# A change to a kernel

A Trainium2 kernel in Tile for eight cores. Each change is traced through the code before it is run; then its result is given, and at the end why.

## The inputs

From the reference program:

~~~python
D_MODEL = 1024
BATCH = 1
SEQ = 512
DEPTH = 2
GRID_W = 64
CHUNK = 128
EPS = 1e-6
MIX_WIDTH = D_MODEL
RET_HEADS = 8
RET_DH = (MIX_WIDTH // 2) // RET_HEADS
RET_WIDTH = RET_HEADS * RET_DH
ROPE_BASE = 10000.0
NA_HEADS = 8
NA_DH = (MIX_WIDTH // 2) // NA_HEADS
NA_WIDTH = NA_HEADS * NA_DH
NA_WIN_R = 8
NA_WIN_C = 16
NA_QBLK = 16
AB_IN_DIM = 4 * RET_WIDTH + 3 * NA_WIDTH
SSD_INNER = 2 * D_MODEL
SSD_HEADDIM = 64
SSD_HEADS = SSD_INNER // SSD_HEADDIM
SSD_GROUPS = 4
SSD_HPG = SSD_HEADS // SSD_GROUPS
SSD_STATE = 128
SSD_CONV = 5
SSD_XBC = SSD_INNER + 2 * SSD_GROUPS * SSD_STATE
SSD_IN_DIM = SSD_INNER + SSD_XBC + 2 * SSD_HEADS
FFN_DIM = 2816
FFN_CONV = 3
N_EVEN = (DEPTH + 1) // 2
N_ODD = DEPTH // 2
kernel_name = 'hybrid_retention_natten_ssd_encoder'
~~~

The reference program's inputs, by name, type and shape, before any split over the cores:

~~~text
x: bfloat16 [1, 512, 1024]
norm_mix_pre: bfloat16 [2, 1024]
norm_mix_post: bfloat16 [2, 1024]
norm_ffn_pre: bfloat16 [2, 1024]
norm_ffn_post: bfloat16 [2, 1024]
ab_w_in: bfloat16 [1, 1024, 3584]
ab_ret_decay_logit: bfloat16 [1, 2, 8]
ab_ret_gn_g: bfloat16 [1, 512]
ab_na_rpb: bfloat16 [1, 8, 15, 31]
ab_w_out: bfloat16 [1, 1024, 1024]
c_w_in: bfloat16 [1, 1024, 5184]
c_conv_w: bfloat16 [1, 5, 3072]
c_conv_b: bfloat16 [1, 3072]
c_dt_bias: bfloat16 [1, 2, 32]
c_a_log: bfloat16 [1, 2, 32]
c_d_skip: bfloat16 [1, 32]
c_norm_g: bfloat16 [1, 2048]
c_w_out: bfloat16 [1, 2048, 1024]
ffn_w_up: bfloat16 [2, 1024, 5632]
ffn_conv_w: bfloat16 [2, 3, 5632]
ffn_conv_b: bfloat16 [2, 5632]
ffn_w_down: bfloat16 [2, 2816, 1024]
~~~

## The kernel

This version passes the check below. Parts that the changes do not touch are left out, as marked.

~~~python
import math
import numpy as np
import ml_dtypes
import concourse.bass as bass
from concourse import mybir
BF = mybir.dt.bfloat16
F32 = mybir.dt.float32
I32 = mybir.dt.int32
AF = mybir.ActivationFunctionType
ALU = mybir.AluOpType
AX = mybir.AxisListType
G = [list(range(8))]
ALL = ("core_a", "core_b", "hbm")
EPS = 1e-6
S = 512
D = 1024
FT = [(0, 128), (128, 128), (256, 96)]
NEG = -1e30
LN8 = math.log(8.0)
def input_shard_spec():
    return {
        "ab_ret_decay_logit": (None, None, ALL),
        "ab_ret_gn_g": (None, ALL),
        "ab_na_rpb": (None, ALL, None, None),
        "c_dt_bias": (None, None, ALL),
        "c_a_log": (None, None, ALL),
        "c_d_skip": (None, ALL),
        "c_norm_g": (None, ALL),
        "c_w_out": (None, ALL, None),
        "ffn_w_down": (None, ALL, None),
    }
# ... lines 32 to 71 left out
def kernel(tc, ins, outs):
# ... lines 73 to 76 left out
    V, A, P, T, SY = nc.vector, nc.scalar, nc.gpsimd, nc.tensor, nc.sync
    cst = {k: nc.inline_tensor(v, name="k_" + k) for k, v in _consts().items()}
    def bc(ap, n):
        return ap.unsqueeze(len(ap.shape)).broadcast_to(list(ap.shape) + [n])
    def hd(ap):
        return ap.rearrange("p (h d) -> p h d", h=4)
    from contextlib import ExitStack
    with ExitStack() as es:
# ... lines 85 to 87 left out
        def sb(shape, dt, name, tag=None, bufs=1):
            if tag is None:
                return pool_[0].tile(shape, dt, name=name)
            return wp.tile(shape, dt, name=name, tag=tag, bufs=bufs)
        def mm(shape=None, dt=F32):
            return pp.tile(shape or [128, 512], dt, name="mm", tag="mm", bufs=5)
        def aux(shape=None, dt=F32):
            return pp.tile(shape or [128, 512], dt, name="aux", tag="aux", bufs=3)
        evn = [0]
        def evac(o, i):
            evn[0] += 1
            if evn[0] % 2:
                A.copy(o, i)
            else:
                V.tensor_copy(o, i)
        def gather(dst, src, stream, pat):
            with tc.collective(replica_groups=G, shared_outs=[dst], sems=1, stream=stream) as cc:
                (rs,) = cc.sems
                inc = cc.remote_dma_broadcast_einops(dst, src, remote_sem=rs, repeat=pat)
                cc.wait_inc(rs, inc, acquire=[dst])
        m0es = ExitStack()
        m0 = m0es.enter_context(tc.sbuf_pool(name="m0", bufs=1))
        def sm0(shape, dt, name):
            return m0.tile(shape, dt, name=name)
# ... lines 112 to 114 left out
        V.memset(epst[:, 1:2], 4 * EPS)
        A.activation(out=actd[:, 0:1], in_=epst[0:1, 0:1], func=AF.Exp)
        zr = sm0([1, 48], BF, "zr")
        V.memset(zr[:], 0.0)
        scr = nc.dram_tensor("rpb_pad", [1, 512], BF)
        P.dma_start(out=scr[:, 0:16], in_=zr[:, 0:16])
        P.dma_start(out=scr[:, 481:512], in_=zr[:, 0:31])
        P.dma_start(out=scr[:, 16:481], in_=ins["ab_na_rpb"][0, :, :, :].rearrange("a b c -> a (b c)"))
        t2 = sm0([16, 15, 48], BF, "t2")
        sa = scr[:, :]
        P.dma_start(out=t2[:], in_=bass.AP(tensor=sa.tensor, offset=sa.offset, ap=[[1, 16], [31, 15], [1, 48]]))
# ... lines 126 to 128 left out
        SY.dma_start(out=pack[:], in_=cst["pack"][:])
        ident = pack[:, 0:128]
        perm = pack[0:64, 128:192]
        x = ins["x"]
# ... lines 133 to 145 left out
        def lw(dst, sec):
            SY.dma_start(out=dst, in_=w_in[0].rearrange("(k p) (s c) -> p k s c", p=128, s=7)[:, :, sec, :][:, :, bass.ds(pid * 64, 64)])
# ... lines 148 to 167 left out
        def load_up(l):
            for kk in range(2):
                for h in range(2):
                    SY.dma_start(out=wu[l][:, 4 * kk:4 * kk + 4, h],
                                 in_=ins["ffn_w_up"][l].rearrange("(k p) c -> p k c", p=128)[:, 4 * kk:4 * kk + 4, bass.ds(pid * 352 + 2816 * h, 352)])
        def load_down(l):
            SY.dma_start(out=wd[l][:, 0:2, :], in_=ins["ffn_w_down"][l, 0:256, :].rearrange("(k p) c -> p k c", p=128))
            SY.dma_start(out=wd[l][0:96, 2, :], in_=ins["ffn_w_down"][l, 256:352, :])
# ... lines 176 to 182 left out
        wz = sb([128, 8, 264], BF, "wz")
        wx = sb([128, 8, 512], BF, "wx")
        SY.dma_start(out=wz[:, :, 0:256], in_=cw[:, :, bass.ds(pid * 256, 256)])
        SY.dma_start(out=wz[:, :, 256:260], in_=cw[:, :, bass.ds(pid * 4 + 5120, 4)])
        SY.dma_start(out=wz[:, :, 260:264], in_=cw[:, :, bass.ds(pid * 4 + 5152, 4)])
        SY.dma_start(out=wx[:, :, 0:256], in_=cw[:, :, bass.ds(pid * 256 + 2048, 256)])
        SY.dma_start(out=wx[:, :, 256:384], in_=cw[:, :, bass.ds(grp * 128 + 4096, 128)])
        SY.dma_start(out=wx[:, :, 384:512], in_=cw[:, :, bass.ds(grp * 128 + 4608, 128)])
        r2 = sb([8, 512], BF, "r2")
        P.memset(r2[:], 0.0)
# ... lines 193 to 208 left out
        load_down(1)
        def rstd_of(o, ss, scale, eps=0):
            A.activation(out=o, in_=ss, func=AF.Sqrt, scale=scale, bias=epst[0:o.shape[0], eps:eps + 1])
            V.reciprocal(o, o)
        junk = sm0([128, 512], BF, "junk")
# ... lines 214 to 219 left out
        V.scalar_tensor_tensor(out=dlf[:, 2:4], in0=dlf[:, 0:2], scalar=-1.0, in1=dlf[:, 0:2], op0=ALU.mult, op1=ALU.min)
        A.activation(out=dlf[:, 2:4], in_=dlf[:, 2:4], func=AF.Exp)
        A.activation(out=dlf[:, 2:4], in_=dlf[:, 2:4], func=AF.Ln, bias=1.0)
        lg = sm0([128, 2], F32, "lg")
        V.scalar_tensor_tensor(out=lg[:], in0=dlf[:, 0:2], scalar=0.0, in1=dlf[:, 2:4], op0=ALU.min, op1=ALU.subtract)
        V.tensor_scalar(out=lg[:, 1:2], in0=lg[:, 1:2], scalar1=-1.0, scalar2=None, op0=ALU.mult)
        A.activation(out=actd[:, 1:2], in_=dlf[0:1, 2:3], func=AF.Sqrt, scale=0.0, bias=1.0)
        ssx = sm0([128, 4], F32, "ssx")
        rx = sm0([128, 4], F32, "rx")
# ... lines 229 to 231 left out
        for t in range(4):
            if t % 2 == 1:
                V.scalar_tensor_tensor(out=sqj[:, 1], in0=xn[:, t], scalar=1.0, in1=xn[:, t], op0=ALU.mult, op1=ALU.mult, accum_out=ssx[:, t:t + 1])
            else:
                A.activation(out=sqj[:, 0], in_=xn[:, t], func=AF.Square, accum_out=ssx[:, t:t + 1])
        for t2_ in range(2):
            rstd_of(rx[:, 2 * t2_:2 * t2_ + 2], ssx[:, 2 * t2_:2 * t2_ + 2], 1.0 / D)
            for t in (2 * t2_, 2 * t2_ + 1):
                V.tensor_scalar(out=hn[:, t], in0=xn[:, t], scalar1=rx[:, t:t + 1], scalar2=None, op0=ALU.mult)
        gt = sb([128, 8, 8], F32, "gt")
        gp = aux([128, 8, 8], BF)
        for k in range(8):
            T.transpose(gp[:, k], r3[:, 128 * k:128 * k + 128], ident[0:8, 0:8])
        V.tensor_copy(gt[:], gp[:])
        for k in range(8):
            tp = mm([128, S], BF)
            for t in range(4):
                T.transpose(tp[:, 128 * t:128 * t + 128], hn[:, t, 128 * k:128 * k + 128], ident)
            if k % 2:
                V.tensor_scalar(out=hT[:, k], in0=tp[:], scalar1=gt[:, k, 0:1], scalar2=None, op0=ALU.mult)
            else:
                A.activation(out=hT[:, k], in_=tp[:], func=AF.Copy, scale=gt[:, k, 0:1])
        dist = sm0([128, 896], F32, "dist")
        P.iota(dist[:], [[1, 896]], base=-384, channel_multiplier=-1, allow_small_or_imprecise_dtypes=True)
# ... lines 256 to 258 left out
        V.tensor_tensor(out=dm1[:, 0], in0=dm1[:, 0], in1=dm1[:, 1], op=ALU.min)
        dmat = sm0([128, 896], F32, "dmat")
        ln8 = sb([128, 1], F32, "ln8")
        P.memset(ln8[:], -LN8)
        A.activation(out=dmat[:], in_=dm1[:, 0], func=AF.Exp, bias=ln8[:])
        nab = sm0([128, 3, 256], BF, "nab")
        for pat, w0 in enumerate((0, -8, -16)):
# ... lines 266 to 280 left out
        for nm, src in (("q", aT), ("k", bT)):
            sw = aux([64, S])
            T.matmul(sw[:], perm, src[0:64, :], start=True, stop=True)
            c1 = sm0([64, S], BF, "rc" + nm)
            V.tensor_tensor(out=c1[:], in0=src[0:64, :], in1=rope[:, 0], op=ALU.mult)
            s1 = sm0([64, S], BF, "rs" + nm)
# ... lines 287 to 296 left out
        for hb in range(2):
            ps = mm([128, 2, 256])
            for i in range(2):
                b = 2 * hb + i
                T.matmul(ps[:, i].rearrange("p (a b) -> p a b", a=8), aT[64:128, 128 * b:128 * b + 128], bv[64:128, :, K0[b]:K0[b] + 32], start=True, stop=False)
                T.matmul(ps[:, i], ident, nab[:, (0, 1, 1, 2)[b]], start=False, stop=True)
            V.tensor_reduce(out=mx[:, 2 * hb:2 * hb + 2], in_=ps[:], axis=AX.X, op=ALU.max)
            V.tensor_scalar(out=mx[:, 2 * hb:2 * hb + 2], in0=mx[:, 2 * hb:2 * hb + 2], scalar1=-0.125, scalar2=None, op0=ALU.mult)
            for i in range(2):
                b = 2 * hb + i
                A.activation(out=pr[:, b], in_=ps[:, i], func=AF.Exp, scale=0.125, bias=mx[:, b:b + 1], accum_out=sm[:, b:b + 1])
        rv = sm0([128, 4, 64], BF, "rv")
        gs = sm0([128, 4, 64], F32, "gs")
# ... lines 310 to 314 left out
        V.tensor_reduce(out=rvm[:], in_=pV[:, :, 0:64], axis=AX.X, op=ALU.add)
        V.tensor_scalar(out=rvm[:], in0=rvm[:], scalar1=1.0 / 64, scalar2=None, op0=ALU.mult)
        V.tensor_tensor(out=rv[:], in0=pV[:, :, 0:64], in1=bc(rvm[:], 64), op=ALU.subtract)
        th = sm0([128, 4, 64], F32, "th")
        A.activation(out=th[:], in_=pV[:, :, 64:128], func=AF.Tanh, scale=0.5)
        V.scalar_tensor_tensor(out=th[:], in0=th[:], scalar=1.0, in1=pV[:, :, 64:128], op0=ALU.add, op1=ALU.mult)
        gh = sm0([128, 64], F32, "gh")
        P.tensor_copy(gh[:], gng[:])
        P.tensor_tensor(out=gs[:], in0=th[:], in1=gh[:].unsqueeze(1).broadcast_to([128, 4, 64]), op=ALU.mult)
# ... lines 324 to 331 left out
        for w in range(8):
            T.transpose(pW[:, w], nvw[:, w // 2, 4 * (w % 2):4 * (w % 2) + 4].rearrange("p a b -> p (a b)"), ident[0:64, 0:64])
        A.copy(vw[:], pW[:])
        yT = sb([128, S], BF, "yT")
# ... lines 336 to 345 left out
        for b in range(4):
            for hf in range(2):
                T.transpose(pTs[:, 2 * b + hf], pr[:, b, 128 * hf:128 * hf + 128], ident)
        prT = sm0([128, 8, 128], BF, "prT")
        A.copy(prT[:], pTs[:])
# ... lines 351 to 356 left out
        for b in range(4):
            A.activation(out=no[:, b], in_=pO[:, b], func=AF.Copy, scale=sm[:, b:b + 1])
        pT = mm([128, S], BF)
        for b in range(4):
            T.transpose(pT[64:128, :].rearrange("p (r c) -> p r c", c=64)[:, :, 16 * b:16 * b + 16], no[:, b], ident)
        A.activation(out=actd[:, 2:3], in_=no[0:1, 3, 0:1], func=AF.Sqrt, scale=0.0, bias=1.0)
        sq = sm0([128, 4, 64], F32, "sq")
        var = sm0([128, 4], F32, "var")
        yc = sm0([128, 4, 64], F32, "yc")
        A.activation(out=sq[:], in_=pY[:], func=AF.Square)
        V.tensor_tensor(out=yc[:], in0=pY[:], in1=gs[:], op=ALU.mult)
        V.tensor_reduce(out=var[:], in_=sq[:], axis=AX.X, op=ALU.add)
        rstd_of(var[:], var[:], 4.0 / 64, 1)
        yr = sm0([128, 4, 64], BF, "yr")
        V.tensor_tensor(out=yr[:], in0=yc[:], in1=bc(var[:], 64), op=ALU.mult)
        A.copy(yT[64:128], pT[64:128])
        pR = mm([64, S], BF)
        for j in range(4):
            T.transpose(pR[:, 128 * j:128 * j + 128], yr[:, j], ident)
        V.tensor_copy(yT[0:64], pR[:])
        xp = aux([128, 8, 66], BF)
        for k in range(8):
            T.transpose(xp[:, k, 0:65], xo[:, 128 * k:128 * k + 128], ident[0:65, 0:65])
        xr = [sb([128, 8, 33], F32, "xrA"), sb([128, 8, 32], F32, "xrB")]
        V.tensor_copy(xr[0][:], xp[:, :, 0:33])
        V.tensor_copy(xr[1][:], xp[:, :, 33:65])
        ones = sb([128, 128], BF, "ones")
        P.memset(ones[:], 1.0)
        ft1 = sb([128, 2, 3, 8], F32, "ft1")
        fp = aux([128, 2, 3, 8], BF)
        for h in range(2):
            for i, (o, n) in enumerate(FT):
                T.transpose(fp[0:n, h, i], r1[:, h, o:o + n], ident[0:8, 0:8])
        for i, (o, n) in enumerate(FT):
            V.tensor_copy(ft1[0:n, :, i], fp[0:n, :, i])
        wuf = [wu[l][:].rearrange("p k a b -> p k (a b)") for l in range(2)]
        for k in range(8):
            P.tensor_scalar(out=wuf[0][:, k], in0=wuf[0][:, k], scalar1=gt[:, k, 4:5], scalar2=1.0, op0=ALU.mult, op1=ALU.mult)
        dg = sb([128, 2, 3, 3, 128], BF, "dg")
        for i, (o, n) in enumerate(FT):
            for tap in range(3):
                P.tensor_scalar(out=dg[0:n, 0, i, tap, 0:n], in0=ident[0:n, 0:n], scalar1=ft1[0:n, 0, i, tap:tap + 1], scalar2=1.0, op0=ALU.mult, op1=ALU.mult)
        m0es.close()
        ones32 = sb([128, 128], F32, "ones32")
        P.memset(ones32[:], 1.0)
        ident32 = sb([128, 128], F32, "ident32")
        P.tensor_copy(ident32[:], ident)
        tri = sb([128, 128], F32, "tri")
        P.memset(tri[:], 1.0)
        P.affine_select(out=tri[:], in_=tri[:], pattern=[[1, 128]], compare_op=ALU.is_ge, fill=0.0, base=0, channel_multiplier=-1)
        smask = sb([128, 2, S], BF, "smask")
        P.memset(smask[:], 0.0)
        P.affine_select(out=smask[:, 0], in_=smask[:, 0], pattern=[[0, 4], [1, 128]], compare_op=ALU.is_ge, fill=NEG, base=0, channel_multiplier=-1)
        P.affine_select(out=smask[:, 1], in_=smask[:, 1], pattern=[[0, 4], [-1, 128]], compare_op=ALU.is_gt, fill=NEG, base=0, channel_multiplier=1)
        ET = mybir.EngineType
        es.enter_context(tc.manual_schedule(engines={ET.PE, ET.Activation, ET.DVE}))
        fill = []
        def filler(n):
            for _ in range(min(n, len(fill))):
                fill.pop(0)()
        def warm(ps, n):
            w_ = min(256, ps.shape[-1])
            for _ in range(n):
                T.matmul(ps[:, 0:w_], ident, wo0[:, 0:w_], start=True, stop=True)
        def act_table(func, dep):
            A.activation(out=actd[:, 3:4], in_=dep, func=func, scale=0.0, bias=1.0)
        def outproj(idx, hf, kparts, khalo=None, pre=None):
            w = 33 if khalo else 32
            src = sb([128, 8, 8, w], BF, f"s{idx}{hf}", f"s{hf}", 1)
            dst = sb([128, 8, 8, w], BF, f"d{idx}{hf}", f"d{hf}", 1)
            for g in range(2):
# ... lines 428 to 435 left out
                def go(q, j, ns):
                    for n in ns:
                        lf, r = kparts[n]
                        T.matmul(pss[q][:, j], lf(4 * g + 2 * q + j), r, start=n == 0, stop=n == last)
                if g == 0 and last:
                    go(0, 0, range(last))
                    go(1, 0, range(last))
                    for q in range(2):
                        go(q, 0, (last,))
                        go(q, 1, range(last + 1))
                else:
                    for q in range(2):
                        for j in range(2):
# ... lines 449 to 459 left out
        class Receive:
            def __init__(self, idx, hf, dw, gpost, final=False, newton=False):
                self.idx, self.hf, self.gpost, self.final, self.newton = idx, hf, gpost, final, newton
                self.dst, self.w = dw
                self.n = f"{idx}{hf}"
            def sums(self, nwarm=0):
                w = self.w
                self.ps = mm([128, 8, w])
                warm(self.ps[:].rearrange("p a b -> p (a b)"), nwarm)
                for r in range(8):
                    T.matmul(self.ps[:].rearrange("p a b -> p (a b)"), ident, self.dst[:, r].rearrange("p a b -> p (a b)"), start=r == 0, stop=r == 7)
                self.sqb = sb([128, 8, w], BF, "sqb" + self.n, "sqb", 2)
                A.activation(out=self.sqb[:], in_=self.ps[:], func=AF.Square)
                self.mg = sb([128, 8, w], F32, "mg" + self.n, "mg", 2)
                V.tensor_tensor(out=self.mg[:], in0=self.ps[:], in1=bc(gt[:, :, self.gpost], w), op=ALU.mult)
            def stat(self, nwarm=0):
                pss = aux([128, 256])
                warm(pss[:], nwarm)
                self.pss = pss[:, 0:self.w]
                for k in range(8):
                    T.matmul(self.pss, ones[:], self.sqb[:, k], start=k == 0, stop=k == 7)
            def newton_steps(self):
# ... lines 482 to 494 left out
                for it in range(2):
# ... lines 496 to 498 left out
                    yield
                    V.scalar_tensor_tensor(out=self.rm[:] if it else y, in0=t[:], scalar=1.5, in1=y, op0=ALU.add, op1=ALU.mult)
                    yield
            def norm(self):
                w, mg = self.w, self.mg
                if not self.newton:
                    self.rm = sb([128, w], F32, "rm" + self.n, "rm", 2)
                    rstd_of(self.rm[:], self.pss, 1.0 / D)
                V.tensor_tensor(out=mg[:], in0=mg[:], in1=self.rm[:].unsqueeze(1).broadcast_to([128, 8, w]), op=ALU.mult)
                xx = xr[self.hf][:, :, 0:w]
                if self.final:
                    V.tensor_tensor(out=xx, in0=xx, in1=mg[:], op=ALU.add)
                    return
                self.h = sb([128, 8, w], BF, "h" + self.n, f"h{self.hf}", 1)
                V.tensor_tensor(out=self.h[:], in0=xx, in1=mg[:], op=ALU.add)
                self.ev = sb([128, 8, 8, w], BF, "e" + self.n, f"e{self.hf}", 1)
                gather(self.ev[:].rearrange("p r d t -> p r (d t)"), self.h[:].rearrange("p d t -> p (d t)"), f"g{self.hf}", "R p f -> S p R f")
                self.sq2 = sb([128, 8, w], BF, "sq2" + self.n, "sq2", 2)
                A.activation(out=self.sq2[:], in_=self.h[:], func=AF.Square)
                V.tensor_tensor(out=xx, in0=xx, in1=mg[:], op=ALU.add)
            def stat2(self, nwarm=0):
                w = self.w
                ps2 = aux([128, 256])
                warm(ps2[:], nwarm)
                ps2 = ps2[:, 0:w]
                for k in range(8):
                    T.matmul(ps2, ones[:], self.sq2[:, k], start=k == 0, stop=k == 7)
                r2_ = self.rs = sb([128, w], F32, "rn" + self.n, "rn", 2)
                rstd_of(r2_[:], ps2, 1.0 / D)
                self.rb = sb([128, 8, w], F32, "rb" + self.n, f"rb{self.hf}", 1)
                gather(self.rb[:], r2_[:], f"rs{self.hf}", "R p t -> S p R t")
        class Ffn:
            def __init__(self, l):
                self.l = l
                self.us = [sb([128, 6, 258], BF, f"us{l}{hf}", f"us{hf}", 1) for hf in range(2)]
                self.act = [sb([128, 3, 256], BF, f"act{l}{hf}", f"act{hf}", 1) for hf in range(2)]
                self.gl = [sb([128, 3, 256], BF, f"gl{l}{hf}", f"gl{hf}", 1) for hf in range(2)]
                P.memset(self.us[0][:, :, 0:1], 0.0)
                P.memset(self.us[1][:, :, 257:258], 0.0)
            def up(self, hf, i, h, r, nwarm=0):
                l, us = self.l, self.us[hf]
                o, n = FT[i]
                ps = mm([128, 8, r.w])
                warm(ps[:].rearrange("p a b -> p (a b)"), nwarm)
                for k in range(8):
                    T.matmul(ps[0:n], wu[l][:, k, h, o:o + n], r.ev[:, :, k, :], start=k == 0, stop=k == 7)
                j = 2 * i + h
                V.tensor_tensor(out=us[0:n, j, 1:257].rearrange("p (r t) -> p r t", r=8), in0=ps[0:n, :, 0:32], in1=r.rb[0:n, :, 0:32], op=ALU.mult)
                if hf == 0:
                    V.tensor_tensor(out=us[0:n, j, 257:258], in0=ps[0:n, 0, 32:33], in1=r.rb[0:n, 0, 32:33], op=ALU.mult)
            def halo(self):
                V.tensor_copy(self.us[1][:, 0:4, 0:1], self.us[0][:, 0:4, 256:257])
                V.tensor_copy(self.us[1][0:96, 4:6, 0:1], self.us[0][0:96, 4:6, 256:257])
            def conv(self, hf, i, h):
                l, us, act, gl = self.l, self.us[hf], self.act[hf], self.gl[hf]
                o, n = FT[i]
                c = 4 * l
                u = us[0:n, 2 * i + h]
                if h == 1:
                    a = act[0:n, i]
                    A.activation(out=a, in_=u[:, 1:257], func=AF.Identity, scale=ft1[0:n, h, i, c + 1:c + 2], bias=ft1[0:n, h, i, c + 3:c + 4])
                    V.scalar_tensor_tensor(out=a, in0=u[:, 0:256], scalar=ft1[0:n, h, i, c:c + 1], in1=a, op0=ALU.mult, op1=ALU.add)
                    V.scalar_tensor_tensor(out=a, in0=u[:, 2:258], scalar=ft1[0:n, h, i, c + 2:c + 3], in1=a, op0=ALU.mult, op1=ALU.add)
                else:
                    pc = mm()
                    for tap in range(3):
                        T.matmul(pc[0:n, 0:256], dg[0:n, l, i, tap, 0:n], u[:, tap:tap + 256], start=tap == 0, stop=tap == 2)
                    A.activation(out=gl[0:n, i], in_=pc[0:n, 0:256], func=AF.Gelu_apprx_tanh, bias=ft1[0:n, h, i, c + 3:c + 4])
                    V.tensor_tensor(out=act[0:n, i], in0=act[0:n, i], in1=gl[0:n, i], op=ALU.mult)
            def parts(self, hf):
                l = self.l
                return [(lambda dt, i=i, n=n: wd[l][0:n, i, 128 * dt:128 * dt + 128], self.act[hf][0:n, i]) for i, (o, n) in enumerate(FT)]
        ORD = [(i, h) for i in range(3) for h in (1, 0)]
        def run_ffn(l, rA, rB, gpost, final, nfill, tail):
            f = Ffn(l)
            f.up(0, *ORD[0], rA, 6)
            rB.stat2()
            act_table(AF.Gelu_apprx_tanh, rB.rs[0:1, 0:1])
            for s in range(1, 6):
                f.up(0, *ORD[s], rA)
                f.conv(0, *ORD[s - 1])
                filler(nfill)
            f.halo()
            f.up(1, *ORD[0], rB)
            f.conv(0, *ORD[5])
            f.up(1, *ORD[1], rB)
            dA = outproj(2 * l + 1, 0, f.parts(0))
            f.conv(1, *ORD[0])
            filler(nfill)
            f.up(1, *ORD[2], rB)
            f.conv(1, *ORD[1])
            filler(nfill)
            f.up(1, *ORD[3], rB)
            f.conv(1, *ORD[2])
            qA = Receive(2 * l + 1, 0, dA, gpost, final, newton=True)
            f.up(1, *ORD[4], rB)
            qA.sums()
            f.conv(1, *ORD[3])
            f.up(1, *ORD[5], rB)
            qA.stat()
            f.conv(1, *ORD[4])
            f.conv(1, *ORD[5])
            for _ in qA.newton_steps():
                pass
            dB = outproj(2 * l + 1, 1, f.parts(1), pre=qA.norm)
            act_table(AF.Sqrt, f.gl[1][0:1, 2, 0:1])
            if not final:
                qA.stat2()
            else:
                tail(0)
            filler(99)
            return qA, Receive(2 * l + 1, 1, dB, gpost, final)
        def mixer_boundary(idx, kpA, khA, kpB, gpost, between=lambda: None, nfill=0):
            dA = outproj(idx, 0, kpA(), khA())
            between()
            dB = outproj(idx, 1, kpB())
            filler(nfill)
            rA, rB = Receive(idx, 0, dA, gpost), Receive(idx, 1, dB, gpost)
            rA.sums(4)
            rA.stat(2)
            rA.norm()
            rB.sums(6)
            rB.stat(2)
            rA.stat2(2)
            rB.norm()
            return rA, rB
        lf0 = lambda dt: wo0[:, 128 * dt:128 * dt + 128]
        ct = sb([128, 4, 8], F32, "ct")
        dgc = sb([128, 4, 5, 128], BF, "dgc")
        spf = sb([128, 3, 8], F32, "spf")
        def f_ct():
            cp = aux([128, 4, 8], BF)
            for i in range(4):
                T.transpose(cp[:, i], r2[:, 128 * i:128 * i + 128], ident[0:8, 0:8])
            V.tensor_copy(ct[:], cp[:])
            V.tensor_copy(spf[:, 0:2], sp[:, 0:2])
            V.tensor_scalar(out=spf[:, 2, 0:4], in0=sp[:, 2, 0:4], scalar1=0.5, scalar2=None, op0=ALU.mult)
        fill.append(f_ct)
        for k in range(8):
            def f_wx(k=k):
                V.tensor_scalar(out=wx[:, k], in0=wx[:, k], scalar1=gt[:, k, 1:2], scalar2=None, op0=ALU.mult)
            def f_wz(k=k):
                V.tensor_scalar(out=wz[:, k], in0=wz[:, k], scalar1=gt[:, k, 1:2], scalar2=None, op0=ALU.mult)
            def f_dg(k=k):
                for m in (2 * k, 2 * k + 1) if k < 6 else (k + 6,):
                    i, tap = divmod(m, 5)
                    A.activation(out=dgc[:, i, tap], in_=ident, func=AF.Copy, scale=ct[:, i, tap:tap + 1])
            def f_dg2(k=k):
                if k >= 2:
                    i, tap = divmod(k + 12, 5)
                    A.activation(out=dgc[:, i, tap], in_=ident, func=AF.Copy, scale=ct[:, i, tap:tap + 1])
            fill += [f_wx, f_dg, f_wz, f_dg2] if k >= 2 else [f_wx, f_dg, f_wz]
        for k in range(2):
            fill.append(lambda k=k: V.tensor_scalar(out=wo1[:, k], in0=wo1[:, k], scalar1=ct[:, k, 6:7], scalar2=None, op0=ALU.mult))
        rA, rB = mixer_boundary(0, lambda: [(lf0, yT[:, 0:256])], lambda: [(lf0, yT[:, 256:257])], lambda: [(lf0, yT[:, 256:512])], 2, nfill=7)
        qA, qB = run_ffn(0, rA, rB, 6, False, 5, None)
        m1es = ExitStack()
        pool_[0] = m1es.enter_context(tc.sbuf_pool(name="m1", bufs=1, reuse_waits="tile"))
        nA = sb([128, 8], F32, "nA")
        rn = sb([128, 4], F32, "rnn")
        rh_ = sb([128, 4], F32, "rnh")
        zs = sb([128, 4, 256], BF, "zs")
        zt = sb([128, 4, 256], F32, "zt")
        dtr = sb([128, 4, 8], F32, "dtr")
        us = sb([128, 4, S + 4], BF, "usd")
        evk = sb([128, 8, S], BF, "evk")
        hl = sb([128, 4, 8, 16], BF, "hl")
        P.memset(hl[:, :, 3:8], 0.0)
        P.memset(us[:, :, 0:2], 0.0)
        P.memset(us[:, :, S + 2:S + 4], 0.0)
        def in_x(hf, i, q, mid=None, nwarm=0):
            ps = mm([128, 8, 32])
            warm(ps[:].rearrange("p a b -> p (a b)"), nwarm)
            for k in range(8):
                if mid and k == 4:
                    mid()
                T.matmul(ps[:], wx[:, k, 128 * i:128 * i + 128], q.ev[:, :, k, :], start=k == 0, stop=k == 7)
            V.tensor_tensor(out=us[:, i, 2 + 256 * hf:258 + 256 * hf], in0=ps[:].rearrange("p a b -> p (a b)"), in1=q.rb[:].rearrange("p a b -> p (a b)"), op=ALU.mult)
        def in_zcopy(hf, q):
            V.tensor_copy(evk[:, :, 256 * hf:256 * hf + 256].rearrange("p d (r t) -> p r d t", r=8), q.ev[:])
        def in_rn(hf, q):
            prn = aux([128, 2])
            for t in range(2):
                T.matmul(prn[:, t:t + 1], q.rb[0:1].rearrange("p a b -> p (a b)")[:, 128 * t:128 * t + 128], ones32[0:1, 0:1], start=True, stop=True)
            V.tensor_copy(rn[:, 2 * hf:2 * hf + 2], prn[:])
            V.tensor_scalar(out=rh_[:, 2 * hf:2 * hf + 2], in0=prn[:], scalar1=0.5, scalar2=None, op0=ALU.mult)
        def in_z(t):
            ps = in_zmm(t)
            in_zdt(t, ps)
            return ps
        def in_zmm(t):
            ps = mm()
            for k in range(8):
                T.matmul(ps[:, 0:264], evk[:, k, 128 * t:128 * t + 128], wz[:, k], start=k == 0, stop=k == 7)
            return ps
        def in_zdt(t, ps):
            V.scalar_tensor_tensor(out=dtr[:, t], in0=ps[:, 256:264], scalar=rn[:, t:t + 1], in1=spf[:, 0], op0=ALU.mult, op1=ALU.add)
        def in_zs(t, ps):
            A.activation(out=zt[:, t], in_=ps[:, 0:256], func=AF.Tanh, scale=rh_[:, t:t + 1])
            V.scalar_tensor_tensor(out=zs[:, t], in0=zt[:, t], scalar=1.0, in1=ps[:, 0:256], op0=ALU.add, op1=ALU.mult)
        def wu1(k):
            V.tensor_scalar(out=wuf[1][:, k], in0=wuf[1][:, k], scalar1=gt[:, k, 5:6], scalar2=None, op0=ALU.mult)
        def dg1(m):
            i, tap = divmod(m, 3)
            n = FT[i][1]
            A.activation(out=dg[0:n, 1, i, tap, 0:n], in_=ident[0:n, 0:n], func=AF.Copy, scale=ft1[0:n, 0, i, 4 + tap:5 + tap])
        dt_ = sb([128, 4, 8], F32, "dt_")
        ld = sb([128, 4, 8], F32, "ld")
        la = sb([128, 4, 8], F32, "la")
        in_x(0, 2, qA, nwarm=6)
        in_zcopy(0, qA)
        in_x(0, 3, qA)
        wu1(0)
        qB.sums(2)
        dg1(0)
        dg1(1)
        in_x(0, 0, qA, qB.stat)
        qB.norm()
        in_rn(0, qA)
        pz = [in_z(0)]
        in_x(0, 1, qA)
        qB.stat2()
        act_table(AF.Exp, qB.rs[0:1, 0:1])
        pz.append(in_z(1))
        A.activation(out=nA[:], in_=spf[:, 1], func=AF.Exp)
        in_zcopy(1, qB)
        in_x(1, 2, qB)
        for t in range(2):
            in_zs(t, pz[t])
        ps2 = in_zmm(2)
        in_rn(1, qB)
        in_zdt(2, ps2)
        ps3 = in_z(3)
        V.scalar_tensor_tensor(out=dt_[:], in0=dtr[:], scalar=-1.0, in1=dtr[:], op0=ALU.mult, op1=ALU.min)
        A.activation(out=dt_[:], in_=dt_[:], func=AF.Exp)
        A.activation(out=dt_[:], in_=dt_[:], func=AF.Ln, bias=1.0)
        V.tensor_copy(xr[0][:, :, 32], qB.ev[:, 0, :, 0])
        in_x(1, 3, qB)
        wu1(1)
        V.scalar_tensor_tensor(out=dt_[:], in0=dtr[:], scalar=0.0, in1=dt_[:], op0=ALU.max, op1=ALU.add)
        V.tensor_scalar(out=ld[:], in0=dt_[:], scalar1=1e-35, scalar2=None, op0=ALU.max)
        V.scalar_tensor_tensor(out=la[:], in0=dt_[:], scalar=-1.0, in1=nA[:].unsqueeze(1).broadcast_to([128, 4, 8]), op0=ALU.mult, op1=ALU.mult)
        A.activation(out=ld[:], in_=ld[:], func=AF.Ln)
        act_table(AF.Exp, ld[0:1, 0, 0:1])
        in_zs(2, ps2)
        in_zs(3, ps3)
        in_x(1, 0, qB)
        pcs = aux([128, 2, 4, 8])
        T.matmul(pcs[:, 0].rearrange("p a b -> p (a b)"), tri[:], la[:].rearrange("p a b -> p (a b)"), start=True, stop=True)
        T.matmul(pcs[:, 1].rearrange("p a b -> p (a b)"), ones32[:], la[:].rearrange("p a b -> p (a b)"), start=True, stop=True)
        in_x(1, 1, qB)
        rc = sb([128, 4, 16], F32, "rc")
        V.tensor_copy(rc[:, :, 0:4], pcs[:, 0, :, 0:4])
        V.tensor_tensor(out=rc[:, :, 4:8], in0=la[:, :, 4:8], in1=pcs[:, 0, :, 4:8], op=ALU.subtract)
        V.tensor_tensor(out=rc[:, :, 8:16], in0=ld[:], in1=rc[:, :, 0:8], op=ALU.subtract)
        bT_ = sb([128, S], BF, "bTs")
        cT_ = sb([128, S], BF, "cTs")
        bct = sb([128, 2, S], F32, "bct")
        xs = sb([128, 4, 256], BF, "xs")
        xt = sb([128, 4, 256], F32, "xt")
        def conv_bc(i, o):
            ps = mm()
            for tap in range(5):
                T.matmul(ps[:], dgc[:, i, tap], us[:, i, tap:tap + S], start=tap == 0, stop=False)
            T.matmul(ps[:], r2[:, 128 * i:128 * i + 128], sel5[:], start=False, stop=True)
            A.activation(out=bct[:, i - 2], in_=ps[:], func=AF.Tanh, scale=0.5)
            V.scalar_tensor_tensor(out=o[:], in0=bct[:, i - 2], scalar=1.0, in1=ps[:], op0=ALU.add, op1=ALU.mult)
        def conv_x(t):
            ps = mm([128, 256])
            T.matmul(ps[:], sel5[:, 0:128], r2[:, 0:256], start=True, stop=False)
            for i in range(2):
                for tap in range(5):
                    T.matmul(ps[:, 128 * i:128 * i + 128], us[:, i, 128 * t + tap:128 * t + tap + 128], dgc[:, i, tap], start=False, stop=i == 1 and tap == 4)
            A.activation(out=xt[:, t], in_=ps[:], func=AF.Tanh, scale=0.5)
            V.scalar_tensor_tensor(out=xs[:, t], in0=xt[:, t], scalar=1.0, in1=ps[:], op0=ALU.add, op1=ALU.mult)
        r1_ = sb([128, 4, 16], F32, "r1_")
        V.tensor_copy(hl[:, :, 0], rc[:])
        V.tensor_tensor(out=r1_[:], in0=rc[:], in1=hl[:, :, 0], op=ALU.subtract)
        V.tensor_copy(hl[:, :, 1], r1_[:])
        V.tensor_tensor(out=hl[:, :, 2], in0=r1_[:], in1=hl[:, :, 1], op=ALU.subtract)
        conv_bc(2, bT_)
        prr = aux([128, S], BF)
        for t in range(4):
            T.transpose(prr[:, 128 * t:128 * t + 128], hl[:, t].rearrange("p a b -> p (a b)"), ident)
        rr = sb([128, S], BF, "rr")
        V.tensor_copy(rr[:], prr[:])
        conv_bc(3, cT_)
        for k in (2, 3, 4):
            wu1(k)
        ex = sb([128, 20, 4], F32, "ex")
        V.tensor_tensor(out=ex[:, 0:3], in0=pcs[:, 1, 0:3, 0:4], in1=rc[:, 0:3, 8:12], op=ALU.add)
        V.tensor_tensor(out=ex[:, 3:5], in0=pcs[:, 1, 1:3, 0:4], in1=ex[:, 0:2], op=ALU.add)
        V.tensor_tensor(out=ex[:, 5], in0=pcs[:, 1, 2, 0:4], in1=ex[:, 3], op=ALU.add)
        V.tensor_copy(ex[:, 6:9], rc[:, 1:4, 12:16])
        V.tensor_tensor(out=ex[:, 9:11], in0=pcs[:, 1, 1:3, 4:8], in1=ex[:, 7:9], op=ALU.add)
        V.tensor_tensor(out=ex[:, 11], in0=pcs[:, 1, 1, 4:8], in1=ex[:, 10], op=ALU.add)
        V.tensor_copy(ex[:, 12:16], rc[:, :, 0:4])
        V.tensor_tensor(out=ex[:, 16:20], in0=pcs[:, 1, :, 4:8], in1=rc[:, :, 4:8], op=ALU.add)
        A.activation(out=ex[:, 0:12], in_=ex[:, 0:12], func=AF.Exp)
        A.activation(out=ex[:, 12:20], in_=ex[:, 12:20], func=AF.Exp, bias=ln8[:])
        conv_x(0)
        conv_x(1)
        wf = sb([128, 8, S], BF, "wf")
        gg = sb([128, 8, S], BF, "gg")
        qks = sb([128, S], BF, "qks")
        bn = sb([128, 4, 128], BF, "bn")
        def decay(r):
            pg = mm()
            T.matmul(pg[:], ssel[:, r], rr[:], start=True, stop=False)
            T.matmul(pg[:], ident, smask[:, 0 if r < 4 else 1], start=False, stop=False)
            for t in range(4):
                T.matmul(pg[:, 128 * t:128 * t + 128], rr[:, 128 * t:128 * t + 128], ssel[:, 8 + r], start=False, stop=t == 3)
            A.activation(out=gg[:, r], in_=pg[:], func=AF.Exp)
        def weigh(r):
            V.tensor_tensor(out=wf[:, r], in0=gg[:, r], in1=qks[:], op=ALU.mult)
        SRC = (0, 1, 2, 0, 1, 0, 1, 2, 3, 2, 3, 3)
        vs = sb([128, 12, 256], BF, "vs")
        vk = sb([128, 4, 256], BF, "vk")
        def vscale(n, e):
            e.tensor_tensor(out=hd(vs[:, n]), in0=hd(xs[:, SRC[n]]), in1=bc(ex[:, n], 64), op=ALU.mult)
        def vskip(t):
            P.tensor_tensor(out=hd(vk[:, t]), in0=hd(xs[:, t]), in1=bc(spf[:, 2, 0:4], 64), op=ALU.mult)
        FP = {1: (0,), 2: (3, 1), 3: (5, 4, 2)}
        BP = {2: (8,), 1: (7, 10), 0: (6, 9, 11)}
        hs = sb([128, 2, 4, 256], BF, "hs")
        yi = sb([128, 2, 4, 256], BF, "yi")
        def state(d, c):
            lst = (FP, BP)[d][c]
            p_ = aux([128, 256])
            for q, n in enumerate(lst):
                T.matmul(p_[:], bn[:, SRC[n]], vs[:, n], start=q == 0, stop=q == len(lst) - 1)
            A.copy(hs[:, d, c], p_[:])
        def y_inter(d, t):
            pi = aux([128, 256])
            T.matmul(pi[:], cT_[:, 128 * t:128 * t + 128], hs[:, d, t], start=True, stop=True)
            V.tensor_tensor(out=hd(yi[:, d, t]), in0=hd(pi[:]), in1=bc(ex[:, 12 + 4 * d + t], 64), op=ALU.mult)
        pq = mm()
        for t in range(4):
            T.matmul(pq[:, 128 * t:128 * t + 128], bT_[:, 128 * t:128 * t + 128], cT_[:, 128 * t:128 * t + 128], start=True, stop=True)
        A.activation(out=qks[:], in_=pq[:], func=AF.Copy, scale=0.125)
        decay(0)
        vskip(0)
        vscale(0, V)
        vscale(3, V)
        pbn = mm([128, 4, 128], BF)
        for t in range(4):
            T.transpose(pbn[:, t], bT_[:, 128 * t:128 * t + 128], ident)
        A.copy(bn[:], pbn[:])
        weigh(0)
        vscale(5, P)
        vskip(1)
        vscale(1, V)
        conv_x(2)
        decay(1)
        weigh(1)
        vscale(6, P)
        vscale(4, V)
        conv_x(3)
        decay(2)
        state(0, 1)
        weigh(2)
        vscale(2, V)
        vskip(2)
        vscale(9, P)
        decay(3)
        state(0, 2)
        weigh(3)
        vscale(8, V)
        vskip(3)
        vscale(11, P)
        y_inter(0, 1)
        vscale(7, V)
        vscale(10, V)
        decay(4)
        state(0, 3)
        weigh(4)
        y_inter(0, 2)
        decay(5)
        state(1, 2)
        state(1, 1)
        weigh(5)
        y_inter(0, 3)
        state(1, 0)
        decay(6)
        weigh(6)
        y_inter(1, 2)
        y_inter(1, 1)
        decay(7)
        act_table(AF.Sqrt, gg[0:1, 7, 0:1])
        y_inter(1, 0)
        weigh(7)
        for k in range(5, 8):
            wu1(k)
        for k in range(2, 9):
            dg1(k)
        ys = sb([128, 4, 256], F32, "ys")
        ysq = sb([128, 2, 256], BF, "ysq")
        ssy = [sb([128, 3], F32, "ssyA"), sb([128, 1], F32, "ssyB")]
        sse = [sb([128, 8, 3], F32, "sseA"), sb([128, 8, 1], F32, "sseB")]
        yT2 = wp.tile([128, 2, S], BF, name="yT2")
        DIRS = [(1,), (0, 1), (0, 1), (0,)]
        def y_intra(t):
            tt = slice(128 * t, 128 * t + 128)
            py = mm([128, 256])
            T.matmul(py[:], ident, vk[:, t], start=True, stop=False)
            for h in range(4):
                hh = slice(64 * h, 64 * h + 64)
                T.matmul(py[:, hh], wf[:, h, tt], xs[:, t, hh], start=False, stop=False)
                T.matmul(py[:, hh], wf[:, 4 + h, tt], xs[:, t, hh], start=False, stop=False)
            for d in DIRS[t]:
                T.matmul(py[:], ident, yi[:, d, t], start=False, stop=d == DIRS[t][-1])
            V.scalar_tensor_tensor(out=ys[:, t], in0=py[:], scalar=rn[:, t:t + 1], in1=zs[:, t], op0=ALU.mult, op1=ALU.mult)
            o = ssy[t // 3][:, t % 3:t % 3 + 1]
            A.activation(out=ysq[:, t % 2], in_=ys[:, t], func=AF.Square, accum_out=o)
        def y_exchange(hf):
            gather(sse[hf][:], ssy[hf][:], f"n{hf}", "R p f -> S p R f")
        def y_scale(hf, ts):
            n = len(ts)
            ssp = sb([128, 2, n], F32, f"ssp{hf}")
            V.tensor_copy(ssp[:], sse[hf][:, bass.ds(grp * 2, 2), :])
            rg_ = sb([128, n], F32, f"rg{hf}")
            V.tensor_tensor(out=rg_[:], in0=ssp[:, 0], in1=ssp[:, 1], op=ALU.add)
            rstd_of(rg_[:], rg_[:], 1.0 / 512, 1)
            yn = sb([128, n, 256], BF, f"yn{hf}")
            for q, t in enumerate(ts):
                V.tensor_scalar(out=yn[:, q], in0=ys[:, t], scalar1=rg_[:, q:q + 1], scalar2=None, op0=ALU.mult)
            return yn
        def y_turn(ts, yn):
            n = len(ts)
            for c in range(2):
                tp = mm([128, n, 128], BF)
                for q in range(n):
                    T.transpose(tp[:, q], yn[:, q, 128 * c:128 * c + 128], ident)
                evac(yT2[:, c, 128 * ts[0]:128 * ts[-1] + 128], tp[:].rearrange("p q t -> p (q t)"))
        for t in range(3):
# ... lines 934 to 942 left out
        lf1 = [(lambda dt, c=c: wo1[:, c, 128 * dt:128 * dt + 128]) for c in range(2)]
        rA, rB = mixer_boundary(2, lambda: [(lf1[c], yT2[:, c, 0:256]) for c in range(2)],
                                lambda: [(lf1[c], yT2[:, c, 256:257]) for c in range(2)],
                                lambda: [(lf1[c], yT2[:, c, 256:512]) for c in range(2)], 3,
# ... lines 947 to 950 left out
        def finish(hf):
            fo = m2.tile([32, D], BF, name=f"fo{hf}")
            for q in range(2):
                ps = mm([32, 4, 128])
                for d in range(4):
                    T.transpose(ps[:, d], xr[hf][:, 4 * q + d, 0:32], ident32[:])
                evac(fo[:, 512 * q:512 * q + 512], ps[:].rearrange("p a b -> p (a b)"))
            fe = m2.tile([32, 8, D], BF, name=f"fe{hf}")
            gather(fe[:], fo[:], f"o{hf}", "R p f -> S p R f")
            SY.dma_start(out=out[0, 256 * hf:256 * hf + 256].rearrange("(r p) d -> p r d", p=32), in_=fe[:])
        qA, qB = run_ffn(1, rA, rB, 7, True, 0, finish)
        qB.sums()
        qB.stat()
        qB.norm()
        finish(1)
~~~

## The check

Each version is built for the chip and then run in the instruction-level simulator with its race detector on. The run must end, and the outputs must be finite and agree with the reference within bounds. A version can fail by a data race, a semaphore race, a deadlock, NaN or inf, wrong values, a read of memory that it has not written, or a refusal by the build. The simulator fills memory that was never written with NaN and refuses most reads of bytes that still belong to an earlier tile. Tile gives a tile its slot at its first write; tiles of one tag take their slots in the order in which the code first writes them, while other ready work may be reordered; a deadlock over slots is found when the kernel is built.

## Change 1, to the kernel above

~~~diff
--- before.py
+++ after.py
@@ -635,8 +635,6 @@
             V.tensor_scalar(out=spf[:, 2, 0:4], in0=sp[:, 2, 0:4], scalar1=0.5, scalar2=None, op0=ALU.mult)
         fill.append(f_ct)
         for k in range(8):
-            def f_wx(k=k):
-                V.tensor_scalar(out=wx[:, k], in0=wx[:, k], scalar1=gt[:, k, 1:2], scalar2=None, op0=ALU.mult)
             def f_wz(k=k):
                 V.tensor_scalar(out=wz[:, k], in0=wz[:, k], scalar1=gt[:, k, 1:2], scalar2=None, op0=ALU.mult)
             def f_dg(k=k):
@@ -647,11 +645,19 @@
                 if k >= 2:
                     i, tap = divmod(k + 12, 5)
                     A.activation(out=dgc[:, i, tap], in_=ident, func=AF.Copy, scale=ct[:, i, tap:tap + 1])
-            fill += [f_wx, f_dg, f_wz, f_dg2] if k >= 2 else [f_wx, f_dg, f_wz]
+            fill += [f_dg, f_wz, f_dg2] if k >= 2 else [f_dg, f_wz]
         for k in range(2):
             fill.append(lambda k=k: V.tensor_scalar(out=wo1[:, k], in0=wo1[:, k], scalar1=ct[:, k, 6:7], scalar2=None, op0=ALU.mult))
         rA, rB = mixer_boundary(0, lambda: [(lf0, yT[:, 0:256])], lambda: [(lf0, yT[:, 256:257])], lambda: [(lf0, yT[:, 256:512])], 2, nfill=7)
-        qA, qB = run_ffn(0, rA, rB, 6, False, 5, None)
+        for k in range(8):
+            P.tensor_scalar(out=wx[:, k], in0=wx[:, k], scalar1=gt[:, k, 1:2], scalar2=1.0, op0=ALU.mult, op1=ALU.mult)
+        for k in range(8):
+            P.tensor_scalar(out=wuf[1][:, k], in0=wuf[1][:, k], scalar1=gt[:, k, 5:6], scalar2=1.0, op0=ALU.mult, op1=ALU.mult)
+        def dg1(m):
+            i, tap = divmod(m, 3)
+            n = FT[i][1]
+            A.activation(out=dg[0:n, 1, i, tap, 0:n], in_=ident[0:n, 0:n], func=AF.Copy, scale=ft1[0:n, 0, i, 4 + tap:5 + tap])
+        qA, qB = run_ffn(0, rA, rB, 6, False, 4, None)
         m1es = ExitStack()
         pool_[0] = m1es.enter_context(tc.sbuf_pool(name="m1", bufs=1, reuse_waits="tile"))
         nA = sb([128, 8], F32, "nA")
@@ -696,26 +702,22 @@
         def in_zs(t, ps):
             A.activation(out=zt[:, t], in_=ps[:, 0:256], func=AF.Tanh, scale=rh_[:, t:t + 1])
             V.scalar_tensor_tensor(out=zs[:, t], in0=zt[:, t], scalar=1.0, in1=ps[:, 0:256], op0=ALU.add, op1=ALU.mult)
-        def wu1(k):
-            V.tensor_scalar(out=wuf[1][:, k], in0=wuf[1][:, k], scalar1=gt[:, k, 5:6], scalar2=None, op0=ALU.mult)
-        def dg1(m):
-            i, tap = divmod(m, 3)
-            n = FT[i][1]
-            A.activation(out=dg[0:n, 1, i, tap, 0:n], in_=ident[0:n, 0:n], func=AF.Copy, scale=ft1[0:n, 0, i, 4 + tap:5 + tap])
         dt_ = sb([128, 4, 8], F32, "dt_")
         ld = sb([128, 4, 8], F32, "ld")
         la = sb([128, 4, 8], F32, "la")
         in_x(0, 2, qA, nwarm=6)
         in_zcopy(0, qA)
         in_x(0, 3, qA)
-        wu1(0)
-        qB.sums(2)
         dg1(0)
         dg1(1)
+        qB.sums(2)
+        dg1(2)
         in_x(0, 0, qA, qB.stat)
         qB.norm()
         in_rn(0, qA)
         pz = [in_z(0)]
+        for m in range(3, 9):
+            dg1(m)
         in_x(0, 1, qA)
         qB.stat2()
         act_table(AF.Exp, qB.rs[0:1, 0:1])
@@ -732,25 +734,27 @@
         V.scalar_tensor_tensor(out=dt_[:], in0=dtr[:], scalar=-1.0, in1=dtr[:], op0=ALU.mult, op1=ALU.min)
         A.activation(out=dt_[:], in_=dt_[:], func=AF.Exp)
         A.activation(out=dt_[:], in_=dt_[:], func=AF.Ln, bias=1.0)
+        in_x(1, 3, qB)
         V.tensor_copy(xr[0][:, :, 32], qB.ev[:, 0, :, 0])
-        in_x(1, 3, qB)
-        wu1(1)
         V.scalar_tensor_tensor(out=dt_[:], in0=dtr[:], scalar=0.0, in1=dt_[:], op0=ALU.max, op1=ALU.add)
         V.tensor_scalar(out=ld[:], in0=dt_[:], scalar1=1e-35, scalar2=None, op0=ALU.max)
         V.scalar_tensor_tensor(out=la[:], in0=dt_[:], scalar=-1.0, in1=nA[:].unsqueeze(1).broadcast_to([128, 4, 8]), op0=ALU.mult, op1=ALU.mult)
         A.activation(out=ld[:], in_=ld[:], func=AF.Ln)
         act_table(AF.Exp, ld[0:1, 0, 0:1])
-        in_zs(2, ps2)
-        in_zs(3, ps3)
         in_x(1, 0, qB)
         pcs = aux([128, 2, 4, 8])
         T.matmul(pcs[:, 0].rearrange("p a b -> p (a b)"), tri[:], la[:].rearrange("p a b -> p (a b)"), start=True, stop=True)
         T.matmul(pcs[:, 1].rearrange("p a b -> p (a b)"), ones32[:], la[:].rearrange("p a b -> p (a b)"), start=True, stop=True)
-        in_x(1, 1, qB)
         rc = sb([128, 4, 16], F32, "rc")
+        r1_ = sb([128, 4, 16], F32, "r1_")
         V.tensor_copy(rc[:, :, 0:4], pcs[:, 0, :, 0:4])
         V.tensor_tensor(out=rc[:, :, 4:8], in0=la[:, :, 4:8], in1=pcs[:, 0, :, 4:8], op=ALU.subtract)
         V.tensor_tensor(out=rc[:, :, 8:16], in0=ld[:], in1=rc[:, :, 0:8], op=ALU.subtract)
+        V.tensor_copy(hl[:, :, 0], rc[:])
+        V.tensor_tensor(out=r1_[:], in0=rc[:], in1=hl[:, :, 0], op=ALU.subtract)
+        in_x(1, 1, qB)
+        V.tensor_copy(hl[:, :, 1], r1_[:])
+        V.tensor_tensor(out=hl[:, :, 2], in0=r1_[:], in1=hl[:, :, 1], op=ALU.subtract)
         bT_ = sb([128, S], BF, "bTs")
         cT_ = sb([128, S], BF, "cTs")
         bct = sb([128, 2, S], F32, "bct")
@@ -771,11 +775,6 @@
                     T.matmul(ps[:, 128 * i:128 * i + 128], us[:, i, 128 * t + tap:128 * t + tap + 128], dgc[:, i, tap], start=False, stop=i == 1 and tap == 4)
             A.activation(out=xt[:, t], in_=ps[:], func=AF.Tanh, scale=0.5)
             V.scalar_tensor_tensor(out=xs[:, t], in0=xt[:, t], scalar=1.0, in1=ps[:], op0=ALU.add, op1=ALU.mult)
-        r1_ = sb([128, 4, 16], F32, "r1_")
-        V.tensor_copy(hl[:, :, 0], rc[:])
-        V.tensor_tensor(out=r1_[:], in0=rc[:], in1=hl[:, :, 0], op=ALU.subtract)
-        V.tensor_copy(hl[:, :, 1], r1_[:])
-        V.tensor_tensor(out=hl[:, :, 2], in0=r1_[:], in1=hl[:, :, 1], op=ALU.subtract)
         conv_bc(2, bT_)
         prr = aux([128, S], BF)
         for t in range(4):
@@ -783,8 +782,10 @@
         rr = sb([128, S], BF, "rr")
         V.tensor_copy(rr[:], prr[:])
         conv_bc(3, cT_)
-        for k in (2, 3, 4):
-            wu1(k)
+        in_zs(2, ps2)
+        in_zs(3, ps3)
+        conv_x(0)
+        conv_x(1)
         ex = sb([128, 20, 4], F32, "ex")
         V.tensor_tensor(out=ex[:, 0:3], in0=pcs[:, 1, 0:3, 0:4], in1=rc[:, 0:3, 8:12], op=ALU.add)
         V.tensor_tensor(out=ex[:, 3:5], in0=pcs[:, 1, 1:3, 0:4], in1=ex[:, 0:2], op=ALU.add)
@@ -794,10 +795,6 @@
         V.tensor_tensor(out=ex[:, 11], in0=pcs[:, 1, 1, 4:8], in1=ex[:, 10], op=ALU.add)
         V.tensor_copy(ex[:, 12:16], rc[:, :, 0:4])
         V.tensor_tensor(out=ex[:, 16:20], in0=pcs[:, 1, :, 4:8], in1=rc[:, :, 4:8], op=ALU.add)
-        A.activation(out=ex[:, 0:12], in_=ex[:, 0:12], func=AF.Exp)
-        A.activation(out=ex[:, 12:20], in_=ex[:, 12:20], func=AF.Exp, bias=ln8[:])
-        conv_x(0)
-        conv_x(1)
         wf = sb([128, 8, S], BF, "wf")
         gg = sb([128, 8, S], BF, "gg")
         qks = sb([128, S], BF, "qks")
@@ -838,6 +835,8 @@
         A.activation(out=qks[:], in_=pq[:], func=AF.Copy, scale=0.125)
         decay(0)
         vskip(0)
+        A.activation(out=ex[:, 0:12], in_=ex[:, 0:12], func=AF.Exp)
+        A.activation(out=ex[:, 12:20], in_=ex[:, 12:20], func=AF.Exp, bias=ln8[:])
         vscale(0, V)
         vscale(3, V)
         pbn = mm([128, 4, 128], BF)
@@ -887,10 +886,6 @@
         act_table(AF.Sqrt, gg[0:1, 7, 0:1])
         y_inter(1, 0)
         weigh(7)
-        for k in range(5, 8):
-            wu1(k)
-        for k in range(2, 9):
-            dg1(k)
         ys = sb([128, 4, 256], F32, "ys")
         ysq = sb([128, 2, 256], BF, "ysq")
         ssy = [sb([128, 3], F32, "ssyA"), sb([128, 1], F32, "ssyB")]
~~~

### Trace

1. The hunks in order.
 - Fill list: `f_wx` is removed. Each k gives `f_dg, f_wz, f_dg2` (k >= 2) or `f_dg, f_wz`.
 - After `mixer_boundary(0, ...)`: eight Pool `tensor_scalar` on `wx[:, k]`, eight on `wuf[1][:, k]`; `dg1` is defined here; nfill goes from 5 to 4.
 - SSD entry: `wu1` is removed; `dg1(0..1)` go before `qB.sums(2)`, `dg1(2)` after it, `dg1(3..8)` after `in_z(0)`.
 - `xr[0][:, :, 32]` copy goes after `in_x(1, 3, qB)`; `wu1(1)` is dropped; `in_zs(2/3)` leave this place; `r1_` and the `hl` writes come earlier, around `in_x(1, 1, qB)`.
 - After `conv_bc(3, cT_)`: `in_zs(2/3)`, then `conv_x(0/1)`, ahead of the DVE `ex` block.
 - The two Exp on `ex` move after `decay(0)` and `vskip(0)`.
 - The late `wu1(5..7)` and `dg1(2..8)` are removed.

2. Fill count. Before: 1 + 2*3 + 6*4 + 2 = 33. After: 1 + 2*2 + 6*3 + 2 = 25. `nfill=7` in the mixer takes `f_ct` and six more, leaving 18. `run_ffn` calls `filler(4)` five times in its loop, so four full calls and one of two empty the list; later calls find `min(n, 0)`. `f_ct` is still element 0, ahead of every `f_dg` that reads `ct` and of the `wo1` scaling by `ct[:, k, 6:7]`. `f_dg` with k = 0..5 covers m = 0..11, k = 6, 7 covers 12, 13, and `f_dg2` covers 14..19. All 20 `dgc` blocks remain written before `conv_bc` and `conv_x`.

3. Pool on `wx`. Is the operand form legal? Out and in0 are bf16 SBUF tiles, scalar1 is `gt`, F32 `[128, 1]` in SBUF, scalar2 is 1.0. The same form appears as `P.tensor_scalar(out=wuf[0][:, k], ...)`. No PSUM operand is present, which the Trainium skill forbids to GpSimd. The scaling is by column 1 once per k, formerly by `f_wx` once per k; no k is scaled twice because `f_wx` is gone. The first reader is `in_x(0, 2, qA)`, traced later; the three `SY.dma_start` into `wx` and the copy into `gt` were traced earlier. Tile orders both sides by tracked accesses to the tile.

4. Pool on `wuf[1]`. Is every k scaled exactly once? Old `wu1` calls were 0, 1, 2..4, 5..7: eight in all. The new loop is 0..7, column 5. `wuf[1]` is a rearranged view of `wu[1]`, so its bytes are the same tile that `up` reads as `wu[l][:, k, h, o:o + n]` with l = 1. That reading happens in `run_ffn(1, ...)`, far later. `run_ffn(0, ...)` reads `wu[0]` only. No `wu1` call survives in the diff's removals: all four call sites are deleted, so no undefined name is left.

5. Could Pool block the run? The 16 new Pool instructions depend on `gt` and weight loads only, neither of which depends on a later gather. They can delay later Pool memsets or collective work, yet cannot complete a cycle. Pool is also outside the set given to `manual_schedule`.

6. `dg1`. Names used are `dg`, `ident`, `ft1`, `FT`, `A`, `AF`, all set before. Calls are m = 0, 1, 2, 3..8: nine, i = 0..2, tap = 0..2. For m = 8, i = 2, n = 96, scale column 4 + 2 = 6 of 8. `dg[:, 1]` is first read in `run_ffn(1)`. The ACT neighbours are `qB.sums` and `in_z`; `dg1` waits on nothing from PE, so ACT order gains no back edge.

7. PSUM slots are the serious question: `ps2` and `ps3` now stay live through `in_x(1,3)`, `in_x(1,0)`, `in_x(1,1)`, `conv_bc(2)`, `conv_bc(3)`. Tag `mm` has 5 slots. At `ps3`, `pz[0]` and `pz[1]` have been read by `in_zs(0/1)`, and `in_x(1,2)` by its DVE multiply, all earlier in ACT and DVE order. So 2 slots are held and 3 rotate: X = `in_x(1,3)`, Y = `in_x(1,0)`, Z = `in_x(1,1)`.

8. Does the rotation move? `conv_bc(2)` is the fourth demand and takes X when DVE has done `in_x(1,3)`'s multiply. DVE reaches that after the first `dt_` operation, which needs `dtr[:, 2]` and `dtr[:, 3]` from `in_zdt`; those are issued before and need `in_rn(1)`. `conv_bc(3)` takes Y: its multiply follows the `ld` and `la` operations on DVE, which need ACT Exp and Ln on `dt_`, issued with no PE dependence after `conv_bc(2)`. `pcs` matmuls need `la` and precede `in_x(1,1)` on PE. `conv_x(0)` takes Z. Then `in_zs(2)` and `in_zs(3)` free both held slots. No wait points forward on the three ordered engines.

9. Would a strict ring differ? Then `conv_bc(2)`, five tiles after `ps2`, would demand the slot of `ps2`, whose reader `in_zs(2)` is behind `conv_bc(3)` on ACT: a cycle. Slots, though, are allotted from a free pool at first write, and only first writes are in code order. X is free by then, so the ring reading is not what applies; some doubt remains as the allocator itself is unseen.

10. Tag `aux`, 3 slots: `pcs` lives until the `ex[:, 16:20]` DVE write, while `prr` takes a second slot. `in_zs` and `conv_x` take none. `prr` transposes need `hl[:, :, 2]` from DVE, which follows the `in_x(1,1)` multiply, itself fed by earlier PE work.

11. `hl` and `r1_`. `rc` columns 0:4, 4:8, 8:16 are all written before `hl[:, :, 0]`. Then come `r1_`, `hl[:, :, 1]` and `hl[:, :, 2]`, in the same dependency order. `hl[:, :, 3:8]` is memset by Pool, tracked. `r1_` is an untagged tile of the same size as before.

12. `xr[0][:, :, 32]` reads `qB.ev`, still live, since tag `e1` is next written by the following boundary's receive. `in_zs(2/3)` read `rh_[:, 2:4]`, written by `in_rn(1)`; `zs` is first read in `y_intra`.

13. `ex`. DVE fills 0:20 (0:3, 3:5, 5, 6:9, 9:11, 11, 12:16, 16:20) before ACT's Exp. Do any readers precede the Exp? `vskip(0)` reads `spf`, and `decay(0)` reads `rr`, `ssel`, `smask`; `vscale(0, V)` comes after. `conv_x(0/1)` write `xs` before `vskip(0)`, and need all of `us`, complete after `in_x(1,1)`.

14. Weighing. `_consts`, `newton_steps` and part of `outproj` are unseen but untouched. Arithmetic is equivalent, each scaling happens once, and all new operands are legal. The riskiest access is `conv_bc(2)`'s first PSUM write while `ps2` and `ps3` are held; it is closed by `in_x`'s `V.tensor_tensor(out=us[:, i, ...], in0=ps[:]...)`, which frees a slot earlier on DVE. The forecast is a pass, with a build-time slot deadlock as the remaining risk.

Verdict before the run: it passes the check (chance of passing: 85 in 100).

### Result

The version passed the check.

## Why change 1 passed

A near version read memory that it had not written, or went out of bounds:

~~~text
concourse.bass_interp.WorkerFailure: Worker process crashed during simulation: 1 (exit code 1), 2 (exit code 1), 3 (exit code 1), 4 (exit code 1), 5 (exit code 1), 6 (exit code 1), 7 (exit code 1), 8 (exit code 1)
Worker 1 raised RuntimeError: Attempt to read data for sbuf tensor dg_605 (id: 78) accessed memory that's uninitialized
(The other workers' errors are in this exception's `raised`, and on stderr.)
~~~

From that version to this one:

~~~diff
--- before.py
+++ after.py
@@ -717,5 +717,5 @@
         in_rn(0, qA)
         pz = [in_z(0)]
-        for m in range(3, 7):
+        for m in range(3, 9):
             dg1(m)
         in_x(0, 1, qA)
~~~

The near version broke at the set of `dg1` calls. Layer 1's conv reads all nine blocks of `dg[:, 1]` through `T.matmul(pc[0:n, 0:256], dg[0:n, l, i, tap, 0:n], ...)`, for i and tap in 0..2. Only `dg1(m)` writes them; Pool's earlier loop fills `dg[0:n, 0, ...]` alone. The passing kernel before the change called `dg1(0)`, `dg1(1)` and `for k in range(2, 9)`. The change deletes that late loop and calls `dg1(0)`, `dg1(1)`, `dg1(2)` and `for m in range(3, 9)`: again m = 0 to 8, each once, all before `run_ffn(1, ...)`.

The near version differs only in `range(3, 7)`, which stops at m = 6. `divmod(7, 3)` is (2, 1) and `divmod(8, 3)` is (2, 2), so taps 1 and 2 of the last row block stay unwritten. Its message says `dg_605` was read while uninitialized. The instruction is not named; likely it is tap 1 of `f.conv(0, *ORD[5])` in layer 1, as `ORD[5]` is (2, 0).

The deciding rule, that every byte these matmuls read must have been written, comes from the check and the message; the coverage comes from the code.

On a chip. No chip run of this version is shown, and a pass in the simulator leaves that open.

The trace in hindsight. The forecast was right. Step 6 decided it: it counts nine calls, m = 0 to 8, all ahead of layer 1's reads. Its remark "The ACT neighbours are `qB.sums` and `in_z`" is false: `in_z` issues only matmuls and a DVE operation. For `dg1(3..8)` the neighbours on ACT are the Square in `qB.norm` and the Sqrt in `qB.stat2`; the conclusion stands.

Steps 8 and 9 guessed at the allocator; the pass settles that this build finds no slot cycle with `ps2` and `ps3` held across both `conv_bc` calls. Step 14 called that PSUM slot the riskiest access, while the near version broke at `dg`. The counts 33, 25 and 18 recompute. Step 13 is false in saying that `conv_x(0/1)` need all of `us`: they read only `us[:, 0:2]`, columns 0 to 259, so of the second half only columns 258 and 259, which `conv_x(1)` takes from `in_x(1, 0, qB)` and `in_x(1, 1, qB)`; the order it concludes still holds.

To carry over. When a change moves the loop that fills a table block by block, list every index the later matmuls read and match each to a call that survives the move, including the last indices of the range.
